# A change to a kernel

A Trainium2 kernel in Tile for eight cores. Each change is traced through the code before it is run; then its result is given, and at the end why.

## The inputs

From the reference program:

~~~python
D_MODEL = 1024
BATCH = 1
SEQ = 1024
DEPTH = 2
GRID_W = 64
CTX_LEN = 256
N_MIXERS = 4
ATT_HEADS = 8
ATT_DK = 64
ATT_DV = 2 * ATT_DK
ATT_QK_WIDTH = ATT_HEADS * 2 * ATT_DK
ATT_WIDTH = ATT_HEADS * ATT_DV
Q_BLOCK = 128
ROPE_BASE = 10000.0
CONF_WIDTH = D_MODEL
CONF_KW = 31
SC_WIDTH = D_MODEL
SC_KW = 3
POOL_WIDTH = D_MODEL
POOL_WINDOWS = (2, 4, 8, 16)
POOL_GROUP = POOL_WIDTH // len(POOL_WINDOWS)
DEEPNORM_ALPHA = (2 * DEPTH) ** 0.25
DEEPNORM_BETA = (8 * DEPTH) ** -0.25
LN_EPS = 1e-5
kernel_name = "hybrid_interleaved_diffusion_block"
_drawn_inputs = setup_float32
def setup_float32(seed: int = 0) -> dict:
    key = jax.random.key(0)
    ks = iter(jax.random.split(key, 64))
    nrm = lambda shape, s: jax.random.normal(next(ks), shape, jnp.float32) * s
    nA, nB, nC, nD = (_layers_of_kind(k) for k in range(N_MIXERS))
    D = D_MODEL
    return {
        "x": nrm((BATCH, SEQ, D), 1.0),
        "c": nrm((BATCH, D), 1.0),
        "ctx": nrm((BATCH, CTX_LEN, D), 1.0),
        "c_ctx": nrm((D,), 1.0),
        "mod_w": nrm((DEPTH, D, 3 * D), D ** -0.5),
        "mod_b": nrm((DEPTH, 3 * D), 0.02),
        "ln_g": 1.0 + nrm((DEPTH, D), 0.05),
        "ln_b": nrm((DEPTH, D), 0.02),
        "attn_w_in": nrm((nA, D, 2 * ATT_QK_WIDTH + 2 * ATT_WIDTH), D ** -0.5),
        "attn_w_out": nrm((nA, ATT_WIDTH, D), ATT_WIDTH ** -0.5 * DEEPNORM_BETA),
        "attn_lambda_q1": nrm((nA, ATT_DK), 0.1),
        "attn_lambda_k1": nrm((nA, ATT_DK), 0.1),
        "attn_lambda_q2": nrm((nA, ATT_DK), 0.1),
        "attn_lambda_k2": nrm((nA, ATT_DK), 0.1),
        "attn_subln_g": 1.0 + nrm((nA, ATT_DV), 0.05),
        "conf_w_in": nrm((nB, D, 3 * CONF_WIDTH), D ** -0.5),
        "conf_dw_w": nrm((nB, CONF_KW, CONF_WIDTH), CONF_KW ** -0.5),
        "conf_dw_b": nrm((nB, CONF_WIDTH), 0.02),
        "conf_ln_g": 1.0 + nrm((nB, CONF_WIDTH), 0.05),
        "conf_ln_b": nrm((nB, CONF_WIDTH), 0.02),
        "conf_w_out": nrm((nB, CONF_WIDTH, D), CONF_WIDTH ** -0.5 * DEEPNORM_BETA),
        "sc_w_in": nrm((nC, D, 4 * SC_WIDTH), D ** -0.5),
        "sc_conv_w": nrm((nC, SC_KW, SC_WIDTH), SC_KW ** -0.5),
        "sc_w_out": nrm((nC, SC_WIDTH, D), SC_WIDTH ** -0.5 * DEEPNORM_BETA),
        "pool_w_in": nrm((nD, D, 2 * POOL_WIDTH), D ** -0.5),
        "pool_w_group": nrm((nD, len(POOL_WINDOWS), POOL_GROUP, POOL_GROUP), POOL_GROUP ** -0.5),
        "pool_scale": 1.0 + nrm((nD, POOL_WIDTH), 0.1),
        "pool_w_out": nrm((nD, POOL_WIDTH, D), POOL_WIDTH ** -0.5 * DEEPNORM_BETA),
    }
def setup_float32(seed=0):
    import zlib
    import numpy as np
    out = dict(_drawn_inputs(seed))
    spreads = {}
    factors = {'mod_b': 5.643,
     'attn_lambda_q1': 200.0,
     'attn_lambda_q2': 45.952,
     'attn_lambda_k2': 23.464,
     'attn_subln_g': 8.0,
     'conf_dw_b': 8.0,
     'conf_ln_g': 8.0,
     'conf_ln_b': 29.984}
    for name, (base, spread) in spreads.items():
        noise = np.random.default_rng([zlib.crc32(name.encode()), seed]).standard_normal(out[name].shape)
        drawn = base * np.exp(spread * noise) if base else spread * noise
        out[name] = __import__('jax').numpy.asarray(drawn.astype(out[name].dtype))
    for name, factor in factors.items():
        out[name] = (out[name] * factor).astype(out[name].dtype)
    return out
def setup_inputs():
    return {k: jnp.asarray(v).astype(jnp.bfloat16) for k, v in setup_float32(0).items()}
~~~

## The kernel

This version passes the check below. Parts that the changes do not touch are left out, as marked.

~~~python
import math
import numpy as np
import ml_dtypes
import concourse.bass as bass
from concourse import mybir
from concourse.masks import make_identity
from concourse.libnrt import logical_to_physical_core_id, get_dma_mask_from_physical
BF = mybir.dt.bfloat16
F32 = mybir.dt.float32
AF = mybir.ActivationFunctionType
OP = mybir.AluOpType
AX = mybir.AxisListType
# ... lines 13 to 15 left out
EPS = 1e-5
# ... lines 17 to 52 left out
def kernel(tc, ins, outs):
    nc = tc.nc
    out = outs[0]
    pid = nc.partition_id()
# ... lines 57 to 60 left out
    with tc.sbuf_pool(name="sb", bufs=1) as sb, tc.sbuf_pool(name="wk", bufs=2) as wk, \
            tc.psum_pool(name="ps", bufs=1) as pp, \
            tc.manual_schedule(engines={mybir.EngineType.PE, mybir.EngineType.DVE, mybir.EngineType.Activation}):
        def S(shape, dt, name, tag=None):
            return sb.tile(shape, dt, name=name, tag=tag or name)
        def big():
            return pp.tile([128, 1024], F32, name="big", tag="big", bufs=2)
        def av(name):
            return pp.tile([128, 512], F32, name=name, tag="av", bufs=3)
        pre = [True]
        def misc(shape, dt):
            if pre[0]:
                return pp.tile(shape, dt, name="avm", tag="av", bufs=3)
            return pp.tile(shape, dt, name="misc", tag="misc", bufs=1)
        ld = nc.sync.dma_start
# ... lines 76 to 83 left out
        ld(out=xo[:], in_=ins["x"][0])
        nc.scalar.dma_start(out=ccol[:, 0:1], in_=ins["c"].rearrange("o p -> p o"))
        ld(out=ccol[:, 1:2], in_=ins["c_ctx"].rearrange("(p o) -> p o", o=1))
        nc.scalar.dma_start(out=mw0[:], in_=ins["mod_w"][0, :, 0:2048])
        ld(out=co[:], in_=ins["ctx"][0])
        ld(out=mbr[:], in_=ins["mod_b"].rearrange("l (i p) -> (l i) p", p=128))
        wact = S([1, 1], F32, "wact")
        nc.scalar.activation(wact[:], warm[0:1, 0:1], AF.Tanh)
        ident_t = S([128, 128], BF, "ident")
        make_identity(nc, ident_t[:])
        ident = ident_t[:]
# ... lines 95 to 99 left out
        def fill(n):
            fp_ = pp.tile([128, 512], F32, name="fill", tag="misc", bufs=1)
            for _ in range(n):
                nc.tensor.matmul(fp_[:], lhsT=warm[:, 0:128], rhs=warm[:], start=True, stop=True)
        fill(5)
        def fill_big(n):
            fp_ = big()
# ... lines 107 to 113 stand in the diff
        e4 = cb[:, 128:160]
        msk = cb[0:32, 160:164]
        sel = cb[0:32, 164:172]
        mm = nc.tensor.matmul
        negh = S([128, 1], F32, "negh")
        nc.gpsimd.memset(negh[:], -0.5)
        inv = S([128, 1], BF, "inv")
        nc.gpsimd.memset(inv[:], 1.0 / 1024)
        def tr(o, i, idn):
            mm(o, lhsT=i, rhs=idn, start=True, stop=True, is_transpose=True)
        xT = S([128, 8, 128], BF, "xT")
        cxT = S([128, 8, 32], BF, "cxT")
        def xtr(j):
            tps = pp.tile([128, 2, 128], BF, name="tps", tag="av", bufs=3)
            for i in range(2):
                k = 2 * j + i
                tr(tps[:, i, :], xo[:, 128 * k:128 * k + 128], ident)
            nc.vector.tensor_copy(xT[:, 2 * j:2 * j + 2, :], tps[:])
# ... lines 132 to 137 left out
        nc.vector.scalar_tensor_tensor(csl[:], cth[:], 1.0, chf[:], op0=OP.add, op1=OP.mult)
# ... lines 139 to 141 left out
        def modpart(n, mw, mps, w):
            for i in range(n):
                last = mm(mps[:, i * w:i * w + w], lhsT=mw[:, 128 * i:128 * i + 128], rhs=csl[:, 0:w], start=(i == 0), stop=True,
# ... lines 145 to 149 left out
        fill(1)
# ... lines 151 to 154 left out
        cps_ = pp.tile([128, 8, 32], BF, name="ctps", tag="av", bufs=3)
        for k in range(8):
            tr(cps_[:, k, :], co[:, 128 * k:128 * k + 128], ident[0:32, 0:32])
        nc.vector.tensor_copy(cxT[:], cps_[:])
        mbp = misc([128, 48], BF)
        tr(mbp[:], mbr[:], ident[0:48, 0:48])
# ... lines 161 to 164 left out
        fill(7)
        mcp0 = S([128, 8, 32], F32, "mcp0")
        with tc.collective(replica_groups=G, shared_outs=[xal[:], cal[:], mcp0[:]], sems=6) as cc:
            def agx(j):
                return cc.remote_dma_broadcast_einops(xall[j], xT[:, 2 * j:2 * j + 2, :], remote_sem=cc.sems[j],
# ... lines 170 to 172 left out
            n1, n2, n3 = agx(1), agx(2), agx(3)
            n4 = cc.remote_dma_broadcast_einops(cal[:], cxT[:], remote_sem=cc.sems[5], repeat="R p k f -> S p R k f")
            cc.wait_inc(cc.sems[0], n0, acquire=[xall[0]])
            fence0 = cc.wait_inc(cc.sems[4], nr, acquire=[mcp0[:]])
            cc.wait_inc(cc.sems[1], n1, acquire=[xall[1]])
            cc.wait_inc(cc.sems[2], n2, acquire=[xall[2]])
            cc.wait_inc(cc.sems[3], n3, acquire=[xall[3]])
            fence1 = cc.wait_inc(cc.sems[5], n4, acquire=[cal[:]])
        def after(inst, fence):
            tc.add_manual_dep(inst.ins, fence.ins.name, mybir.DependencyInfo(mybir.DependencyClass.Sync, mybir.DependencyReason.DATA))
        def ldl(fence, **kw):
            after(nc.sync.dma_start(**kw), fence)
        cos = S([128, 1024], BF, "cos")
        sin = S([128, 1024], BF, "sin")
        ldl(colev, out=wa[1][:], in_=wi[:, :, bass.ds(pid * 128 + 1024, 128)])
        ldl(colev, out=cb[:], in_=d_cb[:])
        ldl(colev, out=cos[:], in_=d_cos[:])
        ldl(colev, out=sin[:], in_=d_sin[:])
# ... lines 191 to 199 stand in the diff
        wci = ins["conf_w_in"][0].rearrange("(k p) n -> p k n", p=128)
        wc = [S([128, 3072], BF, f"wc{k}") for k in range(8)]
        vrow = S([33, 128], BF, "vrow")
        wcr = S([32, 128], BF, "wcr")
        ldl(fence0, out=vrow[0:8, :], in_=ins["conf_ln_g"].rearrange("o (k p) -> (o k) p", p=128))
        ldl(fence0, out=vrow[8:16, :], in_=ins["conf_ln_b"].rearrange("o (k p) -> (o k) p", p=128))
        ldl(fence0, out=vrow[16:24, :], in_=ins["ln_g"][0:1].rearrange("o (k p) -> (o k) p", p=128))
        ldl(fence0, out=vrow[24:32, :], in_=ins["ln_b"][0:1].rearrange("o (k p) -> (o k) p", p=128))
# ... lines 208 to 213 stand in the diff
            nc.vector.tensor_reduce(dst, src, axis=AX.X, op=OP.add)
            nc.vector.tensor_add(dst, dst, bias)
        def misc1(shape, dt):
            return pp.tile(shape, dt, name="misc", tag="misc", bufs=1)
        def gate_diag(l, g):
            gc = S([128, 8], F32, f"gatec{l}")
            nc.vector.tensor_scalar_mul(gc[:], g, 1.0 / ALPHA)
            gd = S([128, 8, 128], BF, f"gated{l}", "gated")
            for k in range(8):
                nc.vector.tensor_scalar_mul(gd[:, k, :], ident, gc[:, k:k + 1])
            W["gd", l] = gd
            W["gr", l] = S([128, 1024], BF, f"gater{l}", "gater")
        def gate_mm(l, h):
            ps = misc1([128, 512], F32)
            mm(ps[:], lhsT=onesb, rhs=W["gd", l][:, 4 * h:4 * h + 4, :].rearrange("p a b -> p (a b)"), start=True, stop=True)
            W["gps", l, h] = ps
        def gate_ev(l, h):
            nc.vector.tensor_copy(W["gr", l][:, 512 * h:512 * h + 512], W["gps", l, h][:])
        mc0 = S([128, 16, 2], F32, "mc0")
        modsum(mc0[:], mcp0[:].rearrange("p r (i w) -> p i w r", w=2), mbc[:, 0:16].unsqueeze(2).to_broadcast([128, 16, 2]))
        hx = [S([128, 1024], BF, f"hx{k}") for k in range(8)]
        hc = [S([128, 256], BF, f"hc{k}") for k in range(8)]
        qT = S([128, 1024], BF, "qT")
        kT = S([128, 1280], BF, "kT")
        qk0 = [big(), big()]
        qk1 = [av("qps1"), av("kps1")]
        def mod_x(k):
            xa = xall[k // 2]
            nc.vector.tensor_scalar(hx[k][:].rearrange("p (r f) -> p r f", r=8), xa[:, :, k % 2, 0:128],
                                    mc0[:, 8 + k, 0:1], mc0[:, k, 0:1], op0=OP.mult, op1=OP.add)
        def mod_c(k):
            nc.vector.tensor_scalar(hc[k][:].rearrange("p (r f) -> p r f", r=8), cal[:, :, k, :],
                                    mc0[:, 8 + k, 1:2], mc0[:, k, 1:2], op0=OP.mult, op1=OP.add)
        def proj(dst, w, h, kk):
            for k in kk:
                mm(dst[:, 0:512], lhsT=wa[w][:, k, :], rhs=hx[k][:, 512 * h:512 * h + 512], start=(k == 0), stop=(k == 7))
        qb = {}
        def evac(which, c, n=512):
            if (which, c // 512) not in qb:
                qb[which, c // 512] = tuple(wk.tile([128, 512], BF, name=nm, bufs=4) for nm in ("qb", "t1", "t2"))
            o = c % 512
            nc.scalar.copy(qb[which, c // 512][0][:, o:o + n], (qk0, qk1)[c // 512][which][:, o:o + n])
        def rope_cos(which, c, n=512, e=None):
            t, t1, _ = qb[which, c // 512]
            o = c % 512
            (e or nc.vector).tensor_tensor(out=t1[:, o:o + n], in0=t[:, o:o + n], in1=cos[:, c:c + n], op=OP.mult)
        def rope_mm(which, c, ps, n=512):
            o = c % 512
            mm(ps, lhsT=rm, rhs=qb[which, c // 512][0][:, o:o + n], start=True, stop=True)
            qb["ps", which, c] = ps
        def rope_sin(which, c, n=512):
            o = c % 512
            nc.vector.tensor_mul(qb[which, c // 512][2][:, o:o + n], qb["ps", which, c], sin[:, c:c + n])
# ... lines 267 to 290 left out
        rope_add(1, 0, 256)
        proj(qk1[1], 1, 1, (2,))
        rope_mm(1, 256, av("rk0")[:, 0:256], 256)
        rope_cos(1, 256, 256)
        rope_sin(1, 256, 256)
        rope_add(1, 256, 256)
        proj(qk1[1], 1, 1, (3,))
# ... lines 298 to 329 stand in the diff
        def rsqrt_(dst, var, eps):
            n = dst.shape[1]
            ve = wk.tile([128, 4], F32, name="ve")
            nc.vector.tensor_scalar_add(ve[:, 0:n], var, eps)
            nc.gpsimd.tensor_tensor(out=dst, in0=ve[:, 0:n], in1=negh[:].to_broadcast([128, n]), op=OP.pow)
        def fold_sg():
            sgc = S([128, 1], F32, "sgc")
            nc.vector.tensor_scalar_mul(sgc[:], sg[:], 0.8)
            nc.vector.tensor_scalar_mul(W["gr", 0][:], W["gr", 0][:], sgc[:])
        def prep_lambda():
            lpf = S([64, 2], F32, "lpf")
            nc.vector.tensor_mul(lpf[:, 0:1], lq[:, 0:1], lq[:, 1:2])
            nc.vector.tensor_mul(lpf[:, 1:2], lq[:, 2:3], lq[:, 3:4])
            W["lpf"] = lpf
        def lambda_exp(lps):
            le = S([128, 2], F32, "le")
            nc.scalar.activation(le[:], lps, AF.Exp)
            nlam = S([128, 1], F32, "nlam")
# ... lines 348 to 354 stand in the diff
            W["vcol"] = vcol
        def prep_mod1():
            mc1 = S([128, 24], F32, "mc1")
            modsum(mc1[:], mcp1[:].rearrange("p r i -> p i r"), mbc[:, 24:48])
            vcol = W["vcol"]
            acol = S([128, 8], F32, "acol")
            bcol = S([128, 8], F32, "bcol")
# ... lines 362 to 364 left out
            W["acol"], W["bcol"] = acol, bcol
            gate_diag(1, mc1[:, 16:24])
        def prep_conv():
            wrep = S([32, 4, 4, 32], BF, "wrep")
            nc.vector.tensor_tensor(out=wrep[:], in0=wcr[:].rearrange("p (g c) -> p g c", g=4).unsqueeze(2).to_broadcast([32, 4, 4, 32]),
                                    in1=msk.unsqueeze(1).unsqueeze(3).to_broadcast([32, 4, 4, 32]), op=OP.mult)
            W["wrep"] = wrep
        def prep_conv2():
            wrep = W["wrep"]
            wps = big()[:, 0:32]
            for g in range(4):
                mm(wps[:, 8 * g:8 * g + 8], lhsT=wrep[:, g].rearrange("p s c -> p (s c)"), rhs=sel, start=True, stop=True)
# ... lines 377 to 379 left out
            nc.gpsimd.tensor_tensor(out=w4[:], in0=wcol[:].unsqueeze(2).to_broadcast([128, 32, 32]),
                                    in1=e4.unsqueeze(1).to_broadcast([128, 32, 32]), op=OP.mult)
            W["w4"] = w4
        def gfold(l, key, ks, e=nc.vector):
            def f():
                w = wo if l == 0 else W["wco"]
                for k in ks:
                    e.tensor_tensor(out=w[:, k, :], in0=w[:, k, :], in1=W["gr", l][:], op=OP.mult)
            return f
        def kctx():
            kcps = av("kc")[:, 0:256]
            for k in range(8):
                mm(kcps, lhsT=wa[1][:, k, :], rhs=hc[k][:], start=(k == 0), stop=(k == 7))
            nc.vector.tensor_copy(kT[:, 1024:1280], kcps)
        wo = S([128, 8, 1024], BF, "wo")
        def gate0_part():
            gmp = misc1([128, 10], F32)
            modpart(8, mwg, gmp, 1)
            mm(gmp[:, 8:10], lhsT=onesf[0:64, :], rhs=W["lpf"][:], start=False, stop=True, skip_group_check=True)
            colg = S([128, 10], F32, "mcolg")
            nc.vector.tensor_copy(colg[:], gmp[:])
            W["colg"] = colg
            gcp = S([128, 8, 8], F32, "gcp")
            W["gcp"] = gcp
            with tc.collective(replica_groups=G, shared_outs=[gcp[:]], sems=1) as cc:
                n = cc.remote_dma_broadcast_einops(gcp[:], colg[:, 0:8], remote_sem=cc.sems[0], repeat="R p f -> S p R f")
                fence2 = cc.wait_inc(cc.sems[0], n, acquire=[gcp[:]])
# ... lines 407 to 414 stand in the diff
            gate_diag(0, g0[:])
# ... lines 416 to 425 stand in the diff
        accs = {}
        def score(s):
            qh, kt = s // 10, s % 10
            sp = big()
            ks = slice(128 * kt, 128 * kt + 128)
            for m in range(2):
                hp = slice(64 * m, 64 * m + 64)
                mm(sp[:, 512 * m:512 * m + 512], lhsT=kT[hp, ks], rhs=qT[hp, 512 * qh:512 * qh + 512], start=True, stop=True)
            p = wk.tile([128, 1024], BF, name="pexp", bufs=4)[:] if s % 12 < 4 else px[:, s % 12 - 4, :]
            nc.scalar.activation(p, sp[:], AF.Exp, scale=0.125)
            pts[s] = p
# ... lines 437 to 440 left out
        def attend(s):
            qh, kt = s // 10, s % 10
            if kt == 0:
                accs[qh] = [av(f"acc{b}") for b in range(3)]
            p = pts[s]
            for i in range(8):
                c0 = 512 * (i % 2) + 128 * (i // 2)
                mm(slot(accs[qh], i), lhsT=p[:, c0:c0 + 128], rhs=vts[kt][:], start=(kt == 0 and i in (0, 1, 6)),
                   stop=(kt == 9), skip_group_check=True)
        def NB(b):
            return 3 if b < 2 else 2
        def view(acc, b):
            return acc[b][:, 0:129 * NB(b)].rearrange("p (a c) -> p a c", c=129)
        lm = S([128, 8], F32, "lm")
# ... lines 455 to 461 stand in the diff
        def lam_mix(i, a, b):
            t0 = wk.tile([128, 128], F32, name="t0", bufs=4)
            lc = 8 * (i // 4) + i % 4
            nc.scalar.activation(t0[:], a, AF.Copy, scale=lrs[:, lc:lc + 1])
            nc.vector.scalar_tensor_tensor(oo_[:, i, :], b, lm[:, i:i + 1], t0[:], op0=OP.mult, op1=OP.add)
        def combine0():
            lr = lrs[:, 0:8]
# ... lines 469 to 471 left out
            nc.vector.tensor_scalar_mul(lm[:, 0:4], lr[:, 4:8], W["nlam"][:])
            for i in range(4):
                lam_mix(i, slot(accs[0], 2 * i)[:, 0:128], slot(accs[0], 2 * i + 1)[:, 0:128])
        def sumsq(i, act=False):
            o = oo_[:, i, :]
            jk = wk.tile([128, 128], F32, name="jk")
            if act:
# ... lines 479 to 497 stand in the diff
                    c0 = 512 * m + 128 * i
                    mm(t[:, 129 * m:129 * m + 129], lhsT=pts[10 + kt][:, c0:c0 + 128], rhs=vts[kt][:],
                       start=(kt == 0 and m == 0), stop=(kt == 9), skip_group_check=True)
        def pair_row(i):
            t = accs[1, i]
            lr2 = lrs[:, 8:16].rearrange("p (m q) -> p m q", m=2)
            nc.vector.reciprocal(lr2[:, :, i], t[:, 0:258].rearrange("p (a c) -> p a c", c=129)[:, :, 128])
            nc.vector.tensor_scalar_mul(lm[:, 4 + i:5 + i], lrs[:, 12 + i:13 + i], W["nlam"][:])
        def pair_mix(i):
            t = accs[1, i]
            lam_mix(4 + i, t[:, 0:128], t[:, 129:257])
            sumsq(4 + i)
            rsqrt_(rs[:, 4 + i:5 + i], ss[:, 4 + i:5 + i], EPS)
        def safe_attention():
            qz = S([128, 2, 128], BF, "qz", "jk0")
            nc.vector.memset(qz[:], 0.0)
            with tc.For_i(0, 8) as qt:
                for m in range(2):
                    hp = slice(64 * m, 64 * m + 64)
                    nc.vector.tensor_copy(qz[hp, m, :], qT[hp, bass.ds(qt * 128, 128)])
                ls = wk.tile([128, 4], F32, name="ls")
                mx = wk.tile([128, 4], F32, name="mxs")
                acc = av("sacc")
                for m in range(2):
                    sa, sc = big(), big()
                    q = qz[:, m, :]
                    mm(sa[:, 0:512], lhsT=q, rhs=kT[:, 0:512], start=True, stop=True)
                    mm(sa[:, 512:1024], lhsT=q, rhs=kT[:, 512:1024], start=True, stop=True)
                    mm(sc[:, 0:256], lhsT=q, rhs=kT[:, 1024:1280], start=True, stop=True)
                    nc.vector.tensor_reduce(mx[:, 0:1], sa[:], axis=AX.X, op=OP.max)
                    nc.vector.tensor_reduce(mx[:, 1:2], sc[:, 0:256], axis=AX.X, op=OP.max)
                    nc.vector.tensor_tensor(out=mx[:, 2:3], in0=mx[:, 0:1], in1=mx[:, 1:2], op=OP.max)
                    nc.vector.tensor_scalar_mul(mx[:, 3:4], mx[:, 2:3], -0.125)
                    pa = wk.tile([128, 1024], BF, name="pa", tag="pexp", bufs=4)
                    pb = wk.tile([128, 1024], BF, name="pb", tag="pexp", bufs=4)
                    nc.scalar.activation(pa[:], sa[:], AF.Exp, scale=0.125, bias=mx[:, 3:4])
                    nc.scalar.activation(pb[:, 0:256], sc[:, 0:256], AF.Exp, scale=0.125, bias=mx[:, 3:4])
                    for k2 in range(5):
                        tpp = misc([128, 2, 128], BF)
                        for i in range(2):
                            kt = 2 * k2 + i
                            tr(tpp[:, i, :], pa[:, 128 * kt:128 * kt + 128] if kt < 8 else pb[:, 128 * (kt - 8):128 * (kt - 8) + 128], ident)
                        pT = wk.tile([128, 2, 128], BF, name="pT", tag="t1", bufs=4)
                        nc.vector.tensor_copy(pT[:], tpp[:])
                        for i in range(2):
                            mm(acc[:, 256 * m:256 * m + 129], lhsT=pT[:, i, :], rhs=vts[2 * k2 + i][:],
                               start=(k2 == 0 and i == 0), stop=(k2 == 4 and i == 1))
                    nc.vector.reciprocal(ls[:, m:m + 1], acc[:, 256 * m + 128:256 * m + 129])
                nc.vector.tensor_mul(ls[:, 2:3], ls[:, 1:2], W["nlam"][:])
                t0 = wk.tile([128, 128], F32, name="st0", tag="t0", bufs=4)
                nc.vector.tensor_scalar_mul(t0[:], acc[:, 0:128], ls[:, 0:1])
                oo = wk.tile([128, 128], F32, name="so", tag="t0", bufs=4)
                nc.vector.scalar_tensor_tensor(oo[:], acc[:, 256:384], ls[:, 2:3], t0[:], op0=OP.mult, op1=OP.add)
                jk = wk.tile([128, 128], F32, name="sjk", tag="jk")
# ... lines 552 to 564 stand in the diff
        proj(qk1[1], 1, 1, range(4, 8))
        for k in range(1, 8):
# ... lines 567 to 612 stand in the diff
        gate_ev(0, 0)
        score(16)
        score(17)
        attend(6)
        gate_mm(0, 1)
        attend(7)
        gate_ev(0, 1)
# ... lines 620 to 698 stand in the diff
            n1 = cc.remote_dma_broadcast_einops(mcp1[:], col1[:], remote_sem=cc.sems[1], repeat="R p f -> S p R f")
            fence3 = cc.wait_inc(cc.sems[0], n, acquire=[yA[:]])
# ... lines 701 to 710 stand in the diff
        g1r = S([128, 1024], BF, "ln_g1", "cos")
        b1r = S([128, 1024], BF, "ln_b1", "sin")
        ldl(fence3, out=g1r[:], in_=ins["ln_g"][1].partition_broadcast(128))
        ldl(fence3, out=b1r[:], in_=ins["ln_b"][1].partition_broadcast(128))
        GR = ((0, 512), (512, 384), (896, 128))
        xps = [av(f"xp{g}") for g in range(3)]
        for ps, (c0, n) in zip(xps, GR):
            mm(ps[:, 0:n], lhsT=ident, rhs=xo[:, c0:c0 + n], start=True, stop=False)
        prep_conv2()
# ... lines 720 to 726 stand in the diff
        nc.vector.memset(u4[:, :, 0:16], 0.0)
        nc.vector.memset(u4[:, :, 1036:1056], 0.0)
# ... lines 729 to 735 stand in the diff
        for h in range(2):
            mm(W["gps1"][h], lhsT=onesb, rhs=W["gd", 1][:, 4 * h:4 * h + 4, :].rearrange("p a b -> p (a b)"),
               start=True, stop=True)
        fill(4)
        mv0 = S([128, 2], F32, "mv0")
        nc.vector.bn_aggr(mv0[:], st0[:])
        nmu0 = S([128, 1], F32, "nmu0")
        rst0 = S([128, 1], F32, "rst0")
        rsqrt_(rst0[:], mv0[:, 1:2], EPS / (ALPHA * ALPHA))
# ... lines 745 to 747 left out
        nc.vector.tensor_scalar(xc[1][:, 0:384], xps[1][:, 0:384], mv0[:, 0:1], None, op0=OP.subtract)
        nc.scalar.activation(xc[1][:, 384:512], xps[2][:, 0:128], AF.Identity, bias=nmu0[:])
        dg0 = S([128, 128], BF, "dg0")
        nc.vector.tensor_scalar_mul(dg0[:], ident, rst0[:])
        h1 = [S([128, 128], BF, f"h1_{k}") for k in range(8)]
        tbm = misc1([128, 512], F32)
        tb = {0: tps2[0][:, 0:128], 1: tps2[0][:, 128:256], 2: tbm[:, 0:128], 3: tbm[:, 128:256],
              6: tbm[:, 256:384], 7: tbm[:, 384:512], 4: xps[2][:, 0:128], 5: xps[2][:, 128:256]}
        for k in tb:
            mm(tb[k], lhsT=xc[k // 4][:, 128 * (k % 4):128 * (k % 4) + 128],
               rhs=dg0[:], start=(k in (0, 2, 4)), stop=True, skip_group_check=True)
        for k in range(8):
            if (k // 2) % 2:
                nc.scalar.activation(h1[k][:], tb[k], AF.Identity, scale=acol[:, k:k + 1], bias=bcol[:, k:k + 1])
            else:
                nc.vector.tensor_scalar(h1[k][:], tb[k], acol[:, k:k + 1], bcol[:, k:k + 1], op0=OP.mult, op1=OP.add)
        for h in range(2):
            nc.vector.tensor_copy(W["gr", 1][:, 512 * h:512 * h + 512], W["gps1"][h])
# ... lines 766 to 768 left out
        nc.gpsimd.tensor_tensor(out=x1[:], in0=x1[:], in1=g0r[:], op=OP.mult)
        nc.gpsimd.tensor_tensor(out=x1[:], in0=x1[:], in1=b0r[:], op=OP.add)
        uT = S([128, 8, 128], BF, "uT", "hx2")
        for j in range(2):
            gg = av("gg")
            gas = (av("ga0"), av("ga1"))
            for dst, base, ii in ((gg, 1024, (0, 1, 2, 3)), (gas[0], 0, (0, 1)), (gas[1], 0, (2, 3))):
                for k in range(8):
                    for i in ii:
                        c0 = base + 128 * (4 * j + i)
                        mm(dst[:, 128 * (i - ii[0]):128 * (i - ii[0]) + 128], lhsT=wc[k][:, c0:c0 + 128], rhs=h1[k][:],
# ... lines 780 to 782 left out
            for e in range(2):
                nc.vector.scalar_tensor_tensor(uT[:, 4 * j + 2 * e:4 * j + 2 * e + 2, :].rearrange("p a b -> p (a b)"),
                                               th[:, 256 * e:256 * e + 256], 1.0, gas[e][:, 0:256], op0=OP.add, op1=OP.mult)
# ... lines 786 to 792 left out
        gfold(1, 1, range(8))()
        zs = S([128, 8, 128], BF, "zs", "hx3")
        for j in range(2):
            gg = av("zz")
            for i in range(4):
                c0 = 2048 + 128 * (4 * j + i)
                for k in range(8):
                    mm(gg[:, 128 * i:128 * i + 128], lhsT=wc[k][:, c0:c0 + 128], rhs=h1[k][:], start=(k == 0), stop=(k == 7))
            nc.scalar.activation(zs[:, 4 * j:4 * j + 4, :].rearrange("p a b -> p (a b)"), gg[:], AF.Silu)
        cv = S([128, 8, 128], BF, "cv", "hx4")
        sq = S([128, 8, 128], BF, "sq", "hx6")
        stp = misc1([128, 8, 2], F32)
        def stats(hs):
            for k in range(hs.start, hs.stop):
                for a, src in enumerate((cv, sq)):
                    mm(stp[:, k, a:a + 1], lhsT=src[:, k, :], rhs=inv[:], start=(k == 0 and a == 0), stop=True,
                       skip_group_check=True)
        prev = None
        for t0_, n in ((0, 512), (512, 384), (896, 128)):
            cps = av("conv")
            for j in range(8):
                for g in range(4):
                    mm(cps[32 * g:32 * g + 32, 0:n], lhsT=w4[:, 8 * g + j, :], rhs=u4[:, g, t0_ + 4 * j:t0_ + 4 * j + n],
                       start=(j == 0), stop=(j == 7), tile_position=(0, 32 * g), skip_group_check=True)
            if prev is not None and prev.start == 0:
# ... lines 818 to 836 left out
        nc.vector.tensor_reduce(me[:], sta[:].rearrange("p r a -> p a r"), axis=AX.X, op=OP.add)
        meb = S([128, 1], BF, "meb")
        nc.scalar.copy(meb[:], me[:, 0:1])
        nm2 = S([128, 1], F32, "nm2")
        nc.vector.scalar_tensor_tensor(nm2[:], me[:, 0:1], -1.0, me[:, 0:1], op0=OP.mult, op1=OP.mult)
        va = S([128, 1], F32, "va")
        nc.vector.scalar_tensor_tensor(va[:], me[:, 1:2], EPS, nm2[:], op0=OP.add, op1=OP.add)
        rst = S([128, 1], BF, "rst")
        nc.gpsimd.tensor_tensor(out=rst[:], in0=va[:], in1=negh[:], op=OP.pow)
# ... lines 846 to 853 stand in the diff
        for ps, (c0, n) in zip(fps, GR):
            mm(ps[:, 0:n], lhsT=ident, rhs=x1[:, c0:c0 + n], start=True, stop=False)
        parts = (0, 1, 2, 4, 6, 8)
        bc = [t[:].unsqueeze(1) for t in bst]
        def sub_(a, b):
            nc.vector.tensor_sub(n1[:, a:b, :], ct[:, a:b, :], bc[0].to_broadcast([128, b - a, 128]))
        def mul_(a, b):
            nc.vector.tensor_mul(n1[:, a:b, :], n1[:, a:b, :], bc[1].to_broadcast([128, b - a, 128]))
            for k in range(a, b):
                nc.scalar.activation(thv[:, k, :], n1[:, k, :], AF.Silu, scale=vcol[:, k:k + 1], bias=vcol[:, 8 + k:9 + k])
        def gate_(a, b):
            nc.vector.tensor_mul(y2[:, a:b, :], thv[:, a:b, :], zs[:, a:b, :])
        sub_(0, 2)
        sub_(2, 4)
        mm(bps[1][:, 0:128], lhsT=rst[:].to_broadcast([128, 128]), rhs=ident, start=True, stop=True)
        nc.scalar.copy(bst[1][:], bps[1][:, 0:128])
        fill(4)
# ... lines 871 to 881 left out
        for kk in ((0,), (1,), (2, 3), (4, 5, 6, 7)):
            for ps, (c0, n) in zip(fps, GR):
                for k in kk:
                    mm(ps[:, 0:n], lhsT=y2[:, k, :], rhs=wco[:, k, c0:c0 + n], start=False, stop=(k == 7))
        st1 = S([128, 3, 6], F32, "st1")
        for g, (ps, (c0, n)) in enumerate(zip(fps, GR)):
            nc.vector.bn_stats(st1[:, g, :], ps[:, 0:n])
# ... lines 889 to 891 left out
        rsqrt_(rst1[:], mv1[:, 1:2], EPS / (ALPHA * ALPHA))
# ... lines 893 to 897 left out
        nc.vector.scalar_tensor_tensor(tf[:], fps[0][:], mv1[:, 0:1], g1r[:, 0:512], op0=OP.subtract, op1=OP.mult)
        nc.scalar.activation(xh[:, 0:384], fps[1][:, 0:384], AF.Identity, bias=nmu1[:])
        nc.scalar.activation(xh[:, 384:512], fps[2][:, 0:128], AF.Identity, bias=nmu1[:])
        for q in range(2):
            cs = slice(256 * q, 256 * q + 256)
            nc.scalar.activation(xh[:, cs], xh[:, cs], AF.Copy, scale=rst1[:])
            nc.vector.scalar_tensor_tensor(xf[:, cs], tf[:, cs], rst1[:], b1r[:, cs], op0=OP.mult, op1=OP.add)
# ... lines 905 to 911 left out
        with tc.collective(replica_groups=G, shared_outs=[wo[:]], sems=NP) as cc:
            for arm in tc.SwitchCoreId([mybir.EngineType.Pool], n=128):
# ... lines 914 to 917 left out
                if me_ == 0:
                    cc.wait_entry_barrier(synchronizes=[wo[:]])
                    tot = sum(bin(get_dma_mask_from_physical(logical_to_physical_core_id(base + r), ph)).count("1")
                              for r in range(1, 8))
                    for i in range(NP):
                        cc.wait_inc(cc.sems[i], tot, acquire=[wo[:, :, CW * i:CW * i + CW]])
                else:
                    for i in range(NP):
                        cs = slice(CW * i, CW * i + CW)
                        cc.remote_dma(wo[:, me_, cs], xf[:, cs], remote_sem=cc.sems[i], pid=ph % 8,
                                      routing_id=arm.pa.rid, dma_engine_mask=msk_)
        for c0, n in ((0, 256), (256, 256), (512, 512)):
            nc.scalar.dma_start(out=out[0, 0:128, c0:c0 + n], in_=xf[:, c0:c0 + n])
        for i in range(NP):
            cs = slice(CW * i, CW * i + CW)
            nc.sync.dma_start(out=out[0, 128:1024, cs].rearrange("(r p) f -> p r f", p=128), in_=wo[:, 1:8, cs])
~~~

## The check

Each version is built for the chip and then run in the instruction-level simulator with its race detector on. The run must end, and the outputs must be finite and agree with the reference within bounds. A version can fail by a data race, a semaphore race, a deadlock, NaN or inf, wrong values, a read of memory that it has not written, or a refusal by the build. The simulator fills memory that was never written with NaN and refuses most reads of bytes that still belong to an earlier tile. Tile gives a tile its slot at its first write; tiles of one tag take their slots in the order in which the code first writes them, while other ready work may be reordered; a deadlock over slots is found when the kernel is built. The race detector takes semaphore waits and drains, with what follows from them, as order. Queue order serves between TensorE's matmuls and transposes, except in the row-tile case below; on another engine it does not order a compute instruction's write after an earlier compute instruction's read, whatever the distance. It also counts as data races, when nothing orders them, two engines on one PSUM bank and 32-partition quadrant, reads included; two matmuls from different row tiles of one tiling mode into one bank and quadrant; and two Pool instructions in which different Q7 cores both read or both write the same 16 partitions, the cores being counted from each operand's start partition. A wait on an engine's compute instruction covers its earlier compute instructions. Most reads of SBUF or PSUM bytes last written under another tensor's name are refused, padding included.

## Change 1, to the kernel above

~~~diff
--- before.py
+++ after.py
@@ -107,7 +107,7 @@
             for _ in range(n):
                 nc.tensor.matmul(fp_[:, 0:512], lhsT=warm[:, 0:128], rhs=warm[:], start=True, stop=True)
         wi = ins["attn_w_in"][0].rearrange("(k p) n -> p k n", p=128)
-        wvz = S([128, 8, 256], BF, "wvz")
+        wv = S([128, 8, 128], BF, "wv")
         wa = [S([128, 8, 128], BF, f"wa{j}") for j in range(2)]
         ld(out=wa[0][:], in_=wi[:, :, bass.ds(pid * 128, 128)])
         rm = cb[:, 0:128]
@@ -191,9 +191,8 @@
         mwg = S([128, 1024], BF, "mwg", "mw")
         lq = S([64, 4], BF, "lq")
         sg = S([128, 1], BF, "sg")
-        ldl(fence0, out=wvz[:, :, 0:128], in_=wi[:, :, bass.ds(pid * 128 + 2048, 128)])
+        ldl(fence0, out=wv[:], in_=wi[:, :, bass.ds(pid * 128 + 2048, 128)])
         ldl(fence0, out=mwg[:], in_=ins["mod_w"][0, :, 2048:3072])
-        ldl(fence0, out=wvz[:, :, 128:256], in_=wi[:, :, bass.ds(pid * 128 + 3072, 128)])
         for j, n in enumerate(["attn_lambda_q1", "attn_lambda_k1", "attn_lambda_q2", "attn_lambda_k2"]):
             ldl(fence0, out=lq[:, j:j + 1], in_=ins[n].rearrange("o p -> p o"))
         ldl(fence0, out=sg[:], in_=ins["attn_subln_g"].rearrange("o p -> p o"))
@@ -208,6 +207,8 @@
         ldl(fence0, out=vrow[32:33, :], in_=ins["conf_dw_b"][:])
         nc.vector.memset(wcr[:], 0.0)
         ldl(fence0, out=wcr[0:31, :], in_=ins["conf_dw_w"][0])
+        for k in range(2):
+            ldl(fence0, out=wc[k][:], in_=wci[:, k, :])
         W = {}
         rowb = [S([128, 1024], BF, f"{nm}0") for nm in ("ln_g", "ln_b")]
         def modsum(dst, src, bias):
@@ -298,32 +299,32 @@
         vts = [S([128, 129], BF, f"vt{t}") for t in range(10)]
         for t in range(10):
             nc.gpsimd.memset(vts[t][:, 128:129], 1.0)
-        gz = S([128, 8, 128], F32, "gz")
         def pv_mm(t, ps):
             for k in range(8):
-                mm(ps, lhsT=hx[k][:, 128 * t:128 * t + 128], rhs=wvz[:, k, 0:128], start=(k == 0), stop=(k == 7))
+                mm(ps, lhsT=hx[k][:, 128 * t:128 * t + 128], rhs=wv[:, k, :], start=(k == 0), stop=(k == 7))
             W["pv", t] = ps
         def pv_ev(t):
             nc.vector.tensor_copy(vts[t][:, 0:128], W["pv", t])
         def pv(t, ps=None):
             pv_mm(t, misc1([128, 128], F32)[:] if ps is None else ps)
             pv_ev(t)
-        def pz_mm(t, ps):
-            for i in range(2):
+        hxo = S([128, 8, 128], BF, "hxo")
+        def mod_own(ks):
+            for k in ks:
+                nc.vector.tensor_scalar(hxo[:, k, :], xT[:, k, :], mc0[:, 8 + k, 0:1], mc0[:, k, 0:1], op0=OP.mult, op1=OP.add)
+        zs1 = S([128, 8, 128], BF, "zs1")
+        def z_mm(h0, ps):
+            for h in range(4):
                 for k in range(8):
-                    mm(ps[:, i, :], lhsT=hx[k][:, 128 * (t + i):128 * (t + i) + 128], rhs=wvz[:, k, 128:256],
+                    mm(ps[:, 128 * h:128 * h + 128], lhsT=W["wz", k][:, 128 * (h0 + h):128 * (h0 + h) + 128], rhs=hxo[:, k, :],
                        start=(k == 0), stop=(k == 7))
-        def pz_gz(t, ps):
-            nc.scalar.activation(gz[:, t:t + 2, :], ps, AF.Silu)
-        def pz(t, ps=None):
-            ps = misc1([128, 2, 128], F32)[:] if ps is None else ps
-            pz_mm(t, ps)
-            pz_gz(t, ps)
+        def z_ev(h0, ps):
+            nc.scalar.activation(zs1[:, h0:h0 + 4, :].rearrange("p a b -> p (a b)"), ps, AF.Silu)
         def vctx():
             ps = misc1([128, 256], F32)
             for i in range(2):
                 for k in range(8):
-                    mm(ps[:, 128 * i:128 * i + 128], lhsT=hc[k][:, 128 * i:128 * i + 128], rhs=wvz[:, k, 0:128],
+                    mm(ps[:, 128 * i:128 * i + 128], lhsT=hc[k][:, 128 * i:128 * i + 128], rhs=wv[:, k, :],
                        start=(k == 0), stop=(k == 7))
             for i in range(2):
                 nc.vector.tensor_copy(vts[8 + i][:, 0:128], ps[:, 128 * i:128 * i + 128])
@@ -348,7 +349,7 @@
             nc.vector.scalar_tensor_tensor(nlam[:], le[:, 1:2], -0.2, le[:, 0:1], op0=OP.add, op1=OP.subtract)
             W["nlam"] = nlam
         def prep_vec():
-            vps = pp.tile([128, 2048], BF, name="vps", tag="big", bufs=2)[:, 0:33]
+            vps = misc1([128, 33], BF)[:]
             tr(vps, vrow[:], ident[0:33, 0:33])
             vcol = S([128, 33], F32, "vcol")
             nc.vector.tensor_copy(vcol[:], vps)
@@ -407,8 +408,13 @@
             ldl(fence2, out=wo[:], in_=ins["attn_w_out"][0].rearrange("(k p) n -> p k n", p=128))
             mw1 = W["mw1"] = S([128, 3072], BF, "mw1", "mw")
             ldl(fence2, out=mw1[:], in_=ins["mod_w"][1])
-            for k in range(6):
-                ldl(fence2, out=wc[k][:], in_=wci[:, k, :])
+            ldl(fence2, out=wc[2][:], in_=wci[:, 2, :])
+        def load_wz():
+            for k in range(8):
+                w = W["wz", k] = S([128, 1024], BF, f"wz{k}", f"hx{k}")
+                ld(out=w[:], in_=wi[:, k, 3072:4096])
+            for k in range(3, 5):
+                ld(out=wc[k][:], in_=wci[:, k, :])
         def gate0_sum():
             g0 = S([128, 8], F32, "g0")
             modsum(g0[:], W["gcp"][:].rearrange("p r i -> p i r"), mbc[:, 16:24])
@@ -416,10 +422,9 @@
         pre[0] = False
         yT = S([128, 8, 128], BF, "yT")
         lrs = S([128, 16], F32, "lrs")
-        og = S([128, 8, 128], BF, "og")
         rs = S([128, 8], F32, "rs")
         dg = S([128, 8, 128], BF, "dg")
-        oo_ = S([128, 8, 128], F32, "oo")
+        oo_ = S([128, 8, 128], BF, "oo")
         ss = S([128, 8], F32, "ss")
         px = S([128, 8, 1024], BF, "px", "xal")
         pts = {}
@@ -455,7 +460,7 @@
         def diag_dg(i):
             nc.vector.tensor_scalar_mul(dg[:, i, :], ident, rs[:, i:i + 1])
         def diag_t(i, ps):
-            mm(ps, lhsT=og[:, i, :], rhs=dg[:, i, :], start=True, stop=True)
+            mm(ps, lhsT=oo_[:, i, :], rhs=dg[:, i, :], start=True, stop=True)
         def load_silu():
             t = wk.tile([1, 1], F32, name="wact2")
             nc.scalar.activation(t[:], warm[0:1, 0:1], AF.Silu)
@@ -479,19 +484,14 @@
                 nc.scalar.activation(jk[:], o, AF.Square, scale=1.0 / math.sqrt(128.0), accum_out=ss[:, i:i + 1])
             else:
                 nc.vector.scalar_tensor_tensor(jk[:], o, 1.0 / 128, o, op0=OP.mult, op1=OP.mult, accum_out=ss[:, i:i + 1])
-        def gated(i, e):
-            e.tensor_tensor(out=og[:, i, :], in0=oo_[:, i, :], in1=gz[:, i, :], op=OP.mult)
-        def post0g():
-            for i in range(4):
-                gated(i, nc.gpsimd)
         def post0c_mm():
             W["pt"] = misc1([128, 512], F32)
             for i in range(4):
                 diag_t(i, W["pt"][:, 128 * i:128 * i + 128])
         def post0c_ev():
-            nc.vector.tensor_copy(yT[:, 0:4, :].rearrange("p a b -> p (a b)"), W["pt"][:])
+            nc.scalar.copy(yT[:, 0:4, :].rearrange("p a b -> p (a b)"), W["pt"][:])
         def pair_av(i):
-            t = av(f"accp{i}")[:] if i < 3 else big()[:, 0:512]
+            t = av(f"accp{i}")[:] if i > 1 else big()[:, 0:512]
             accs[1, i] = t
             for kt in range(10):
                 for m in range(2):
@@ -552,13 +552,12 @@
                 nc.vector.scalar_tensor_tensor(jk[:], oo[:], 1.0 / 128, oo[:], op0=OP.mult, op1=OP.mult, accum_out=ls[:, 3:4])
                 rr = wk.tile([128, 4], F32, name="srs")
                 rsqrt_(rr[:, 0:1], ls[:, 3:4], EPS)
-                nc.vector.scalar_tensor_tensor(og[:, bass.ds(qt, 1), :].rearrange("p a b -> p (a b)"), oo[:], rr[:, 0:1],
-                                               gz[:, bass.ds(qt, 1), :].rearrange("p a b -> p (a b)"), op0=OP.mult, op1=OP.mult)
+                nc.vector.tensor_scalar_mul(oo_[:, bass.ds(qt, 1), :].rearrange("p a b -> p (a b)"), oo[:], rr[:, 0:1])
             for i in (6, 7):
                 nc.vector.tensor_copy(dg[:, i, :], ident)
             tp = misc([128, 6, 128], BF)
             for i in range(6):
-                tr(tp[:, i, :], og[:, i, :], ident)
+                tr(tp[:, i, :], oo_[:, i, :], ident)
             nc.vector.tensor_copy(yT[:, 0:6, :], tp[:])
         score(0)
         score(1)
@@ -567,46 +566,48 @@
             mod_c(k)
         prep_lambda()
         evac(1, 512)
+        score(2)
+        score(3)
         pv_mm(0, misc1([128, 128], F32)[:])
         rope_mm(1, 512, av("rk1")[:])
         rope_cos(1, 512, e=nc.gpsimd)
         pv_ev(0)
-        score(2)
-        score(3)
         pv_mm(1, misc1([128, 128], F32)[:])
         rope_sin(1, 512)
         rope_add(1, 512)
         pv_ev(1)
+        score(4)
+        score(5)
         kctx()
         gate0_part()
-        score(4)
-        score(5)
-        pv(2)
-        pv(3, av("pv3")[:, 0:128])
         rope_mm(0, 512, av("rq1")[:])
         rope_sin(0, 512)
         rope_add(0, 512)
         score(6)
         score(7)
+        pv(2)
+        pv(3, av("pv3")[:, 0:128])
+        score(8)
+        score(9)
         pv(4)
         attend(0)
         prep_conv()
-        score(8)
-        score(9)
-        pv(5)
         lambda_exp(W["colg"][:, 8:10])
-        attend(1)
         score(10)
         score(11)
+        pv(5)
+        attend(1)
+        mod_own(range(4))
+        score(12)
+        score(13)
         pv(6)
         gate0_sum()
         attend(2)
-        score(12)
-        score(13)
-        pv(7)
         attend(3)
         score(14)
         score(15)
+        pv(7)
+        load_wz()
         attend(4)
         gate_mm(0, 0)
         attend(5)
@@ -620,79 +621,69 @@
         fold_sg()
         score(18)
         score(19)
+        load_silu()
         vctx()
+        mod_own(range(4, 8))
         gfold(0, 0, (0,))()
-        load_silu()
         gfold(0, 0, (1,))()
         gfold(0, 0, (3,), nc.gpsimd)()
         gfold(0, 0, (4,), nc.gpsimd)()
+        pair_av(0)
         attend(8)
-        gfold(0, 0, (2,))()
         attend(9)
         combine0()
-        pz(0)
         for i in range(4):
             sumsq(i, True)
-        rsqrt_(rs[:, 0:4], ss[:, 0:4], EPS)
-        pz(2, big()[:, 0:256].rearrange("p (a b) -> p a b", a=2))
-        post0g()
-        pair_av(0)
+        pair_av(1)
         prep_vec()
         pair_row(0)
-        for i in range(4):
+        pair_mix(0)
+        rsqrt_(rs[:, 0:4], ss[:, 0:4], EPS)
+        pair_row(1)
+        pair_mix(1)
+        for i in range(5):
             diag_dg(i)
-        pair_mix(0)
+        pair_av(2)
         post0c_mm()
-        pair_av(1)
-        pair_row(1)
         post0c_ev()
-        pair_mix(1)
-        pair_av(2)
         pair_row(2)
         pair_mix(2)
-        diag_dg(4)
         pair_av(3)
-        zp = big()
+        zp = (av("zp0"), big())
         pair_row(3)
         diag_dg(5)
         inr = S([128, 16], F32, "inr")
         nc.vector.tensor_scalar(inr[:], lrs[:], LR_HI, None, op0=OP.is_lt)
         cnt = S([128, 1], F32, "cnt")
         nc.vector.scalar_tensor_tensor(inr[:], lrs[:], LR_LO, inr[:], op0=OP.is_gt, op1=OP.mult, accum_out=cnt[:])
-        pz4 = misc1([128, 2, 128], F32)
-        pz_mm(4, pz4)
-        gps = zp[0:1, 512:513]
+        pair_mix(3)
+        z_mm(0, zp[0])
+        gps = zp[1][0:1, 512:513]
         mm(gps, lhsT=cnt[:], rhs=onesf[:, 0:1], start=True, stop=True)
-        pz6 = zp[:, 0:256].rearrange("p (a b) -> p a b", a=2)
-        pz_mm(6, pz6)
-        pair_mix(3)
-        pz_gz(4, pz4[:])
         flag = S([1, 1], mybir.dt.int32, "flag")
         nc.scalar.copy(flag[:], gps)
-        pz_gz(6, pz6)
-        gated(4, nc.vector)
-        gated(5, nc.vector)
-        diag_dg(6)
         ta = misc1([128, 256], F32)
         for i in (4, 5):
             diag_t(i, ta[:, 128 * (i - 4):128 * (i - 4) + 128])
-        gated(6, nc.vector)
-        gated(7, nc.vector)
+        diag_dg(6)
+        nc.scalar.copy(yT[:, 4:6, :].rearrange("p a b -> p (a b)"), ta[:])
+        z_ev(0, zp[0][:])
         diag_dg(7)
-        nc.vector.tensor_copy(yT[:, 4:6, :].rearrange("p a b -> p (a b)"), ta[:])
         fv = nc.values_load(flag[0:1, 0:1], min_val=0, max_val=NSUM)
         with tc.If(fv < NSUM):
             safe_attention()
-        tb_ = av("tb")
+        tb_ = misc1([128, 256], F32)
         for i in (6, 7):
             diag_t(i, tb_[:, 128 * (i - 6):128 * (i - 6) + 128])
-        nc.vector.tensor_copy(yT[:, 6:8, :].rearrange("p a b -> p (a b)"), tb_[:, 0:256])
-        m1p = misc1([128, 24], F32)
+        nc.vector.tensor_copy(yT[:, 6:8, :].rearrange("p a b -> p (a b)"), tb_[:])
+        m1p = big()[:, 0:24]
         modpart(24, W["mw1"], m1p, 1)
         col1 = S([128, 24], F32, "mcol1")
-        nc.vector.tensor_copy(col1[:], m1p[:])
+        nc.vector.tensor_copy(col1[:], m1p)
         mcp1 = S([128, 8, 24], F32, "mcp1")
         load_silu()
+        z_mm(4, zp[1][:, 0:512])
+        z_ev(4, zp[1][:, 0:512])
         yA = S([128, 8, 128], BF, "yA", "xT")
         with tc.collective(replica_groups=G, shared_outs=[yA[:], mcp1[:]], sems=2) as cc:
             n = cc.remote_dma_broadcast_einops(yA[:], yT[:], remote_sem=cc.sems[0], rearrange="R p S f -> S p R f")
@@ -701,10 +692,10 @@
             cc.wait_inc(cc.sems[1], n1, acquire=[mcp1[:]])
         u4 = S([128, 4, 1056], BF, "u4", "mw")
         g0r, b0r = rowb
+        for k in (5, 6, 7):
+            ldl(fence3, out=wc[k][:], in_=wci[:, k, :])
         for t, nm in zip(rowb, ("ln_g", "ln_b")):
             ldl(fence3, out=t[:], in_=ins[nm][0].partition_broadcast(128))
-        for k in (6, 7):
-            ldl(fence3, out=wc[k][:], in_=wci[:, k, :])
         wco = S([128, 8, 1024], BF, "wco", "xal")
         ldl(fence3, out=wco[:], in_=ins["conf_w_out"][0].rearrange("(k p) n -> p k n", p=128))
         W["wco"] = wco
@@ -720,7 +711,10 @@
         gfold(0, 0, (5,))()
         gfold(0, 0, (6,))()
         gfold(0, 0, (7,))()
-        fill(4)
+        yz = S([128, 8, 128], BF, "yz")
+        for k in (0, 2, 4, 6):
+            nc.vector.tensor_mul(yz[:, k:k + 2, :], yA[:, k:k + 2, :], zs1[:, k:k + 2, :])
+        fill(2)
         prep_mod1()
         acol, bcol = W["acol"], W["bcol"]
         vcol, w4 = W["vcol"], W["w4"]
@@ -729,7 +723,7 @@
         st0 = S([128, 3, 6], F32, "st0")
         for g, (ps, (c0, n)) in enumerate(zip(xps, GR)):
             for k in range(8):
-                mm(ps[:, 0:n], lhsT=yA[:, k, :], rhs=wo[:, k, c0:c0 + n], start=False, stop=(k == 7))
+                mm(ps[:, 0:n], lhsT=yz[:, k, :], rhs=wo[:, k, c0:c0 + n], start=False, stop=(k == 7))
             nc.vector.bn_stats(st0[:, g, :], ps[:, 0:n])
         tps2 = [big(), big()]
         W["gps1"] = tps2[1][:, 0:512], tps2[1][:, 512:1024]
@@ -846,8 +840,8 @@
         bps = [misc1([128, 128], F32), big()]
         bst = [S([128, 128], BF, f"bst{a}") for a in range(2)]
         y2 = S([128, 8, 128], BF, "y2", "hx7")
-        n1 = S([128, 8, 128], BF, "n1", "wvz")
-        thv = S([128, 8, 128], BF, "thv", "gz")
+        n1 = S([128, 8, 128], BF, "n1", "wv")
+        thv = S([128, 8, 128], BF, "thv")
         fps = [av(f"fp{g}") for g in range(3)]
         mm(bps[0][:], lhsT=meb[:].to_broadcast([128, 128]), rhs=ident, start=True, stop=True)
         nc.scalar.copy(bst[0][:], bps[0][:])
~~~

### Trace

1. Hunks in order.
   - `wvz` [128,8,256] becomes `wv` [128,8,128], and its z-half load goes.
   - `wc[0..1]` load after `wcr`.
   - `gz`, `pz_mm`, `pz_gz` and `pz` go. `hxo`, `mod_own`, `zs1`, `z_mm` and `z_ev` come.
   - `vps` moves from tag big to misc.
   - `load_wz` puts `wz{k}` under tags `hx{k}`, and the `wc` loads are split.
   - `og` goes, and `oo_` becomes BF.
   - `post0c_ev` moves to ScalarE. `pair_av` swaps big and av.
   - `safe_attention` writes and transposes `oo_`.
   - The main sequence is reordered, and `zp` becomes `(av, big)`.
   - `tb_` goes av to misc, and `m1p` goes misc to big.
   - `z_mm(4)` and `z_ev(4)` come after the `If`. `yz` is formed after the gather.
   - `n1` takes tag `wv`, and `thv` its own tag.

2. `wv`: is any read of the missing half left? `pv_mm` and `vctx` use `wv[:, k, :]`, written by the fence0 load. `n1` (2048 B per partition) reuses tag `wv` of the same size. SBUF per partition: removed are 2048 (`wvz` to `wv`), 4096 (`gz`), 2048 (`og`) and 2048 (`oo_`), total 10240. Added are `hxo`, `zs1`, `yz` and `thv`, 4 x 2048 = 8192. The sum falls by 2048 B.

3. `wc`: which k are loaded? 0 and 1 with fence0, 2 in the fence2 block, 3 and 4 in `load_wz`, and 5, 6, 7 after fence3. All eight, once each.

4. `load_wz` runs after `pv(7)`. Could the loads overwrite `hx` too early? The readers of `hx` are `proj` and `pv_mm`; the last is `pv(7)`, printed just before. `vctx` and `kctx` use `hc`. Tile holds each slot until those readers are done. Later tags hx2, hx3, hx4, hx6 and hx7 take tiles after `z_mm(4)`. `mod_own` reads `xT` and `mc0`; `yA` takes tag `xT` only after both calls. Clean.

5. `oo_` in BF: `lam_mix` writes it from VectorE, `sumsq` reads it, and `diag_t` uses it as lhsT beside the BF `dg`. In the safe arm `tr(tp[:, i, :], oo_[:, i, :], ident)` has BF in and a BF PSUM tile out. Operands match. The order inside the safe arm also serves: `oo_` 6 and 7 are written there and go through `diag_t` with identity `dg`.

6. `vps` as misc [128,33] BF: an odd 2-byte transpose pairs the last slot with zero, which lands in element 33, not read by `tensor_copy(vcol[:], vps)`. No neighbour is harmed.

7. PSUM tags: big has 2 slots of 2 banks, av 3, misc 1; 8 banks. First run of the reordered end: `score(18)` and `score(19)` occupy both big slots until their Exp. `pair_av(0)` takes one big slot, while `accs[0]` holds all three av banks until `combine0()`. `pair_av(1)` takes the other big slot. Their readers are `pair_row(0)`, `pair_mix(0)`, `pair_row(1)` and `pair_mix(1)`, all before `pair_av(2)`. `accp2` and `accp3` then take av banks freed by `combine0`, and `zp0` the third. In misc, `vps` is released by the `vcol` copy, `pt` by `post0c_ev`, and `ta` by its scalar copy. No wait is stuck up to here.

8. Now `zp = (av("zp0"), big())`. The big member `zp[1]` is first written by `mm(gps, lhsT=cnt[:], ...)` with `gps = zp[1][0:1, 512:513]`, before the `If`. Its readers: `nc.scalar.copy(flag[:], gps)` before the `If`, and `z_ev(4, zp[1][:, 0:512])` after it. So one big slot is held across the whole conditional. Does anything inside need both?

9. In `safe_attention`, `sa, sc = big(), big()`. With `zp[1]` in slot 0, `sa` takes slot 1 at its first matmul. `sc` is first written by `mm(sc[:, 0:256], ...)` and needs a slot. `sa` cannot go first: `nc.scalar.activation(pa[:], sa[:], AF.Exp, ..., bias=mx[:, 3:4])` needs `mx[:, 3:4]`, which comes from the maximum over both `sa` and `sc`. `zp[1]` cannot go either: its last accesses, `z_mm(4, ...)` and `z_ev(4, ...)`, stand after the `If`, whose body is scheduled as one unit. So `sc` waits for `zp[1]`, whose release waits for the end of the `If`, which waits for `sc`. The first trip, m = 0, is already stuck.

10. Did the earlier code avoid this? There `pz_gz(6, pz6)` and the flag copy, the last reads of `zp`, stood before the `If`; both big slots were free inside. The change removed that release. Whether the branch is taken at run time does not matter, since slots are allocated for its instructions when the kernel is built.

11. Other places. `zp[0]` is read by `z_ev(0, ...)` before the `If`, so `sacc` gets an av bank; misc is free after the `ta` copy. After the `If`, `m1p` takes the second big slot beside `zp[1]`, which would fit. `gps` lies in the second bank of `zp[1]` and `z_mm(4)` in the first, so the start flags do not interact.

12. `gfold`: the removed `gfold(0, 0, (2,))()` stood between `attend(8)` and `attend(9)`. The remaining calls are k = 0, 1, 3, 4 and then 5, 6, 7; no added line folds k = 2, and lines 613 to 720 are all printed or in the diff. Row block `wo[:, 2, :]` would stay without the gate and sub-norm factors, so the mixed result would be wrong. That is a second fault, visible only if the kernel runs.

13. The `yz` products, BF inputs on all 128 partitions, are written for k pairs 0, 2, 4 and 6, covering 0 to 7, before the `wo` matmuls. Legal.

14. Ranking: the slot cycle between `zp[1]` and `sc` is met at build, on every schedule, before any value exists. The missing fold of k = 2 would follow as wrong values. The forecast is a deadlock over the big slots.

Verdict before the run: it deadlocks (chance of passing: 3 in 100).

### Result

The version deadlocked.

~~~text
concourse.bass_interp.DeadlockException: Deadlock detected!
Tile big_1034 (needed by I-1014, BassTileConditionalBlock from kernel.py::673) is waiting for a slot of tag 'big' (without tag= or offset=, a tile's tag is its name) of pool 'ps' (bufs=2); only 1 of that tag's slots is held (by big_942), but this control-flow block can't start until as many are free as its body uses.
If the tiles on a line above must be live at the same time, raise bufs= for their tag or give some of them another tag.
Core 0, ins I-1155, InstMatmult from kernel.py::463 deadlocked waiting for instruction I-1144, InstTensorCopy from kernel.py::557 to complete in instruction I-1155
Core 0, ins I-1155, InstMatmult from kernel.py::463 deadlocked waiting for instruction I-1143, InstTensorScalarPtr from kernel.py::555 to complete in instruction I-1155
Core 0, ins I-1155, InstMatmult from kernel.py::463 deadlocked waiting for instruction I-1014, BassTileConditionalBlock from kernel.py::673 to start in instruction I-1155
Core 0, ins I-1155, InstMatmult from kernel.py::463 deadlocked waiting for instruction I-1147, InstMatmult from kernel.py::123 to start in instruction I-1155
Core 0, ins I-1156, InstMatmult from kernel.py::463 deadlocked waiting for instruction I-1143, InstTensorScalarPtr from kernel.py::555 to complete in instruction I-1156
Core 0, ins I-1156, InstMatmult from kernel.py::463 deadlocked waiting for instruction I-1145, InstTensorCopy from kernel.py::557 to complete in instruction I-1156
Core 0, ins I-1156, InstMatmult from kernel.py::463 deadlocked waiting for instruction I-1155, InstMatmult from kernel.py::463 to start in instruction I-1156
Core 0, ins I-1156, InstMatmult from kernel.py::463 deadlocked waiting for instruction I-1147, InstMatmult from kernel.py::123 to start in instruction I-1156
Core 0, ins I-1157, InstTensorCopy from kernel.py::678 deadlocked waiting for instruction I-1155, InstMatmult from kernel.py::463 to complete in instruction I-1157
[cut]
~~~

## Trying a fix

Steps 8 to 10 found it: `big_942` is `zp[1]`, held by `z_mm(4, ...)` and `z_ev(4, ...)` after conditional I-1014; `big_1034` is a tile of its body, whose `sa` and `sc` need both slots. Step 12's lost k = 2 fold needs its call back.

~~~diff
--- before.py
+++ after.py
@@ -627,4 +627,5 @@
         gfold(0, 0, (0,))()
         gfold(0, 0, (1,))()
+        gfold(0, 0, (2,))()
         gfold(0, 0, (3,), nc.gpsimd)()
         gfold(0, 0, (4,), nc.gpsimd)()
@@ -683,6 +684,7 @@
         mcp1 = S([128, 8, 24], F32, "mcp1")
         load_silu()
-        z_mm(4, zp[1][:, 0:512])
-        z_ev(4, zp[1][:, 0:512])
+        zq = big()
+        z_mm(4, zq[:, 0:512])
+        z_ev(4, zq[:, 0:512])
         yA = S([128, 8, 128], BF, "yA", "xT")
         with tc.collective(replica_groups=G, shared_outs=[yA[:], mcp1[:]], sems=2) as cc:
~~~

The flag copy becomes the last use of `zp[1]`, so both big slots are free for the conditional. After it, `m1p` and `zq` fit the two slots, and both are read before `prep_conv2`. No SBUF is added. The restored fold completes k = 0 to 7, after `fold_sg` and before the `wo` matmuls. The remaining risk is a fault in the reordered sequence or the left-out lines that the deadlock hid. Chance of passing: 80 in 100.

The patched version passed the check.

The pass confirms that ending `zp[1]` at the flag copy and giving `z_mm(4, ...)` its own tile `zq` after the `If` lets the kernel build and agree with the reference; it was not run on a chip. The patch removes the slot held across the block and leaves `z_mm(4, ...)` after it, where change 1 had put it. The restored fold of k = 2 takes back one removed line; no run tested it alone.

## Why change 1 failed

The deciding rule is in the build's message, as it puts it for tag `big`: this control-flow block can't start until as many slots are free as its body uses; that holds here whether or not the branch is taken at run time. Before the change, the last reads of `zp`, the flag copy and `pz_gz(6, pz6)`, stood before the `If`, so no tile of tag `big` was held across it.

On a chip. The build stops while the instructions are being ordered, so no program exists and nothing reaches a chip.

The trace in hindsight. The forecast was right. Steps 8 and 10 decided it: one tile of `zp` live on both sides of the `If`, and the earlier reads before the block that had protected it.

Step 9 counts the two slots that the body needs, but its "The first trip, m = 0, is already stuck" is false: by the message the block never starts, so no trip is reached. For the same reason its "`sa` takes slot 1 at its first matmul" does not happen, and in place of "`sc` waits for `zp[1]`" the whole block waits for two free slots.

Step 2's space count holds on recount: 10240 B removed against 8192 B added.

Step 12's second fault, the lost fold of k = 2, was not run alone. The patched version does not have it: it restores `gfold(0, 0, (2,))()`.

To carry over. When a change moves the last use of a tile past a control-flow block, compare the slots of its tag that are still free at the block with those that the body uses, even if the branch is rarely taken. When calls are reordered, also check that every index of a split sequence is still called.
